# A change to a kernel

A Trainium2 kernel in Tile. Each change is traced through the code before it is run; then its result is given, and at the end why.

## The inputs

From the reference program:

~~~python
D_MODEL = 1024
BATCH = 1
SEQ = 256
DEPTH = 2
D_FF = 2752
HEAD_DIM = 64
HEAD_SLOTS = 16
NUM_BUCKETS = 32
T5_MAX_EXACT = 16
T5_MAX_DIST = 128
Q_BLOCK = 128
GATHER_Q_BLOCK = 32
RMS_EPS = 1e-6
NEG_INF = -1e30
MLA_HEADS = 8
MLA_NOPE = 64
MLA_ROPE = 32
MLA_V = 64
MLA_Q_LORA = 256
MLA_KV_LORA = 128
ROPE_THETA = 10000.0
NSA_HEADS = 8
NSA_GROUPS = 2
NSA_HPG = NSA_HEADS // NSA_GROUPS
NSA_CMP_LEN = 32
NSA_CMP_STRIDE = 16
NSA_CMP_HID = 256
NSA_SLC_BLOCK = 64
NSA_SLC_TOP = 8
NSA_WINDOW = 512
NSA_FORCED = 1e6
DIL_PAIRS = ((128, 1), (512, 4), (2048, 16))
DIL_HPG = 4
DIL_SLOTS = len(DIL_PAIRS) * DIL_HPG
MOBA_HEADS = 4
MOBA_BLOCK = 256
MOBA_TOP = 3
EV_SPLITS = (MLA_Q_LORA, MLA_KV_LORA, MLA_ROPE, NSA_HEADS * HEAD_DIM) + (NSA_GROUPS * HEAD_DIM,) * 6 + (3 * NSA_HEADS,)
EV_COLS = sum(EV_SPLITS)
EV_OUT = MLA_HEADS * MLA_V + NSA_HEADS * HEAD_DIM
OD_SPLITS = (DIL_SLOTS * HEAD_DIM,) * 3 + (MOBA_HEADS * HEAD_DIM,) * 3
OD_COLS = sum(OD_SPLITS)
def setup_inputs(seed: int = 0) -> dict:
    key = jax.random.key(seed)
    keys = iter(jax.random.split(key, 32))
    def nrm(shape, scale):
        return jax.random.normal(next(keys), shape, jnp.float32) * scale
    return {
        'x': nrm((BATCH, SEQ, D_MODEL), 1.0),
        'c': nrm((BATCH, D_MODEL), 1.0),
        't5_bias': nrm((NUM_BUCKETS, HEAD_SLOTS), 0.5),
        'ada_w': nrm((DEPTH, D_MODEL, 9 * D_MODEL), D_MODEL ** -0.5),
        'ada_b': nrm((DEPTH, 9 * D_MODEL), 0.02),
        'norm_g': 1.0 + nrm((DEPTH, 3, D_MODEL), 0.05),
        'ffn_w_in': nrm((DEPTH, 2, D_MODEL, 2 * D_FF), D_MODEL ** -0.5),
        'ffn_w_out': nrm((DEPTH, 2, D_FF, D_MODEL), D_FF ** -0.5),
        'ev_w_in': nrm((N_EVEN, D_MODEL, EV_COLS), D_MODEL ** -0.5),
        'ev_w_out': nrm((N_EVEN, EV_OUT, D_MODEL), EV_OUT ** -0.5),
        'mla_q_norm_g': 1.0 + nrm((N_EVEN, MLA_Q_LORA), 0.05),
        'mla_kv_norm_g': 1.0 + nrm((N_EVEN, MLA_KV_LORA), 0.05),
        'mla_w_uq': nrm((N_EVEN, MLA_Q_LORA, MLA_HEADS * (MLA_NOPE + MLA_ROPE)), MLA_Q_LORA ** -0.5),
        'mla_w_ukv': nrm((N_EVEN, MLA_KV_LORA, MLA_HEADS * (MLA_NOPE + MLA_V)), MLA_KV_LORA ** -0.5),
        'mla_qk_g': 1.0 + nrm((N_EVEN, 2, MLA_NOPE + MLA_ROPE), 0.05),
        'nsa_cmp_pe': nrm((N_EVEN, 2, NSA_CMP_LEN, HEAD_DIM), 0.1),
        'nsa_cmp_w1': nrm((N_EVEN, 2, NSA_CMP_LEN * HEAD_DIM, NSA_CMP_HID), (NSA_CMP_LEN * HEAD_DIM) ** -0.5),
        'nsa_cmp_w2': nrm((N_EVEN, 2, NSA_CMP_HID, HEAD_DIM), NSA_CMP_HID ** -0.5),
        'nsa_qk_g': 1.0 + nrm((N_EVEN, 2, HEAD_DIM), 0.05),
        'od_w_in': nrm((N_ODD, D_MODEL, OD_COLS), D_MODEL ** -0.5),
        'od_w_out': nrm((N_ODD, OD_OUT, D_MODEL), OD_OUT ** -0.5),
        'dil_qk_g': 1.0 + nrm((N_ODD, 2, HEAD_DIM), 0.05),
        'moba_qk_g': 1.0 + nrm((N_ODD, 2, HEAD_DIM), 0.05),
    }
def setup_inputs(seed=0):
    import zlib
    import numpy as np
    out = dict(_drawn_inputs(seed))
    spreads = {}
    factors = {'mla_q_norm_g': 8.0,
     'mla_kv_norm_g': 4.141,
     'mla_qk_g': 8.0,
     'nsa_cmp_pe': 4.83,
     'nsa_qk_g': 8.0,
     'dil_qk_g': 8.0,
     'moba_qk_g': 8.0}
    for name, (base, spread) in spreads.items():
        noise = np.random.default_rng([zlib.crc32(name.encode()), seed]).standard_normal(out[name].shape)
        drawn = base * np.exp(spread * noise) if base else spread * noise
        out[name] = jnp.asarray(drawn.astype(out[name].dtype))
    for name, factor in factors.items():
        out[name] = (out[name] * factor).astype(out[name].dtype)
    return out
~~~

## The kernel

This version passes the check below. Parts that the changes do not touch are left out, as marked.

~~~python
import math
from contextlib import ExitStack
import numpy as np
import concourse.bass as bass
import concourse.tile as tile
from concourse import mybir
from concourse._compat import with_exitstack
F32 = mybir.dt.float32
I32 = mybir.dt.int32
F32R = mybir.dt.float32r
AF = mybir.ActivationFunctionType
OP = mybir.AluOpType
# ... lines 13 to 37 left out
):
# ... lines 39 to 43 left out
    slots = ctx.enter_context(tc.tile_pool(name="slots", bufs=NS))
# ... lines 45 to 47 left out
    psum = ctx.enter_context(tc.tile_pool(name="psum", bufs=4, space=bass.MemoryType.PSUM))
    dram = ctx.enter_context(tc.tile_pool(name="dram", bufs=1, space=bass.MemoryType.DRAM))
    ctx.enter_context(tc.manual_schedule())
    def acc():
        return psum.tile([128, 512], F32, tag="acc", name="acc")
    def wps():
        return psum.tile([128, 512], F32, tag="w", name="wps")
    jobs, tiles, done_flags = [], {}, []
# ... lines 56 to 62 left out
    live = []
# ... lines 64 to 75 left out
            t = slots.tile([128, SLOT], F32, name="slot")
# ... lines 77 to 106 left out
    def prep(later=False):
# ... lines 108 to 127 left out
        def rest():
# ... lines 129 to 132 left out
        if later:
            owed.append(rest)
        else:
            rest()
# ... lines 137 to 393 left out
    def keep_warm(ps, n):
        for _ in range(n):
            T.matmul(ps[:, 384:512], lhsT=ident, rhs=ident, start=True, stop=True)
# ... lines 397 to 443 left out
                o = mod_tile(modG, 0)[:, c0:c0 + 4]
                V.scalar_tensor_tensor(o, ps[:, 0:4], 1.0, bcol, op0=OP.add, op1=OP.add)
                V.tensor_tensor(o, o, vec[2][:, c0:c0 + 4], op=OP.mult)
        return [lambda jh=jh, js=js: part(jh, js) for jh in range(2) for js in CUT], finP, finV
    def norm_steps(n):
        st = []
        i, b = divmod(n, 3)
        def part(m, js):
            if not st:
                st.append(small.tile([128, 512], F32, tag="ada", name="ada", bufs=3))
            products(st[0], slot4(("norm", n, m)), c32[:, 4 * m:4 * m + 4], js, m == 0)
            if js[-1] == 3:
                done(("norm", n, m))
        def fin():
            ps = bank[0]()
            for c in range(4):
                T.matmul(ps[:, 4 * c:4 * c + 4], lhsT=st[0][:, 128 * c:128 * c + 128], rhs=cp[:, CP_G4:CP_G4 + 4],
                         start=c == 0, stop=c == 3, skip_group_check=True)
            v = ps[:, 0:16].rearrange("p (c g) -> p g c", g=4)
            bcol = vec[i][:, 24 * b:24 * b + 16].rearrange("p (g c) -> p g c", g=4)
            V.tensor_tensor(mod_tile(modS, n).rearrange("p (g c) -> p g c", g=2), v[:, 0:2], bcol[:, 0:2], op=OP.add)
            o = mod_tile(modG, n)
            V.scalar_tensor_tensor(o.rearrange("p (g c) -> p g c", g=2), v[:, 2:4], 1.0, bcol[:, 2:4],
                                   op0=OP.add, op1=OP.add)
            V.tensor_tensor(o, o, vec[2][:, 8 * n:8 * n + 8], op=OP.mult)
        return None, [(("norm", n, m), lambda m=m, js=js: part(m, js)) for m in range(8) for js in CUT], [(FBN[n], fin)]
    def gate_steps(n, q):
        st = []
        i, b = divmod(n, 3)
        s = 6 * b + q
        def begin():
            st.append(small.tile([128, 512], F32, tag="ada", name="ada", bufs=3))
            G.memset(st[0], 0.0)
            G.dma_start(st[0][0:1, :], AP(ada_b, i * 9 * D + s * 512, [[512, 1], [1, 512]]))
        def part(jh, js):
            products(st[0], slot4(("ada", i, s, jh)), cact[:, 4 * jh:4 * jh + 4], js, False)
            if js[-1] == 3:
                done(("ada", i, s, jh))
        def finA():
            st.extend(keep.tile([128, 512], F32R, tag="ytmp", name="ahl", bufs=2) for _ in range(2))
            A.activation(st[1], st[0], AF.Copy)
            owed.append(lambda: V.tensor_tensor(st[2], st[0], st[1].bitcast(F32), op=OP.subtract))
        def finB():
            settle()
            ps = bank[0]()
            if q == 4:
                gates[n] = keep.tile([128, D], F32, tag="gate", name="gate", bufs=1)
            for z in range(2):
                T.matmul(ps, lhsT=onesr, rhs=st[1 + z], start=z == 0, stop=z == 1)
            A.activation(gates[n][:, (q - 4) * 512:(q - 3) * 512], ps, AF.Copy, scale=1.0 if n % 3 == 1 else 0.5)
        return begin, [(("ada", i, s, jh), lambda jh=jh, js=js: part(jh, js)) for jh in range(2) for js in CUT], \
            [(2, finA), (FBG, finB)]
    bgq, fins, tick = [], [], [0]
    fin_tick = [0]
    late_u = [0]
    bank = [acc]
    TRE = 3
    TRF = 4
    TRO = 4
    SPL = (1, 0, 0)
    SN = 4, 3, 2, 3
    SA = 3
    SP = 1
    LT = 3
    EAR = 99
    CR = 0, 0, 0, 0, 0, 0, 0, 0, 0, 0
    OT = (0,), (1, 2), (3,), (4,)
    SO = 2
    HELP = ((0, 3), (1, 3)), ((0, 3),), (), ((1, 3),)
    LB = nc.sync, nc.sync, nc.sync
    OF = (7, 8, 9, 10)
    TTJ = 5
    PRE = 1, 1, 1, 1, 1
    OG = 1, 1, 1, 1, 1, 1
    FG = 1, 1, 1, 1, 1, 1, 1, 1, 1, 1, 1, 1, 0, 0, 0, 0
    RG = 1, 1, 1, 1, 1, 1, 1, 1, 1, 1
    C0 = 1
    NT = 3
    AH = 1, 1, 1, 1, 1
    FBN = 0, 5, 12, 5, 5, 5
# ... lines 524 to 529 stand in the diff
    PA = 1, 1, 1, 1, 1, 1, 1, 1, 1, 1, 1, 1, 1, 1, 1, 1, 1, 1, 1, 0
    PT = 1, 1, 1, 1, 0, 0, 0, 0
    PD = 0, 0, 0, 0, 1, 1, 1, 1
    PC = 1, 1, 1, 1, 1, 1, 1, 1
    PB = 1, 1, 1, 1, 1, 1, 1, 1
    QT = 0, 0, 0, 0, 0, 0, 0, 0
    QD = 0, 0, 0, 0, 0, 0, 0, 0
    QC = 0, 0, 0, 0, 0, 0, 0, 0
    QB = 0, 0, 0, 0, 1, 1, 1, 1, 1, 1, 1, 1, 0, 0, 0, 0
    QA = 0, 0, 0, 0, 0, 0, 0, 1, 1, 1, 1, 1, 1, 1
    parts_of = {}
    def bg_fill(slots_):
        todo = []
        for kind, n, *a in slots_:
            key = (n, a[0]) if kind == "gate" else (n,)
            if key not in parts_of:
                parts_of[key] = begin, parts, fin = gate_steps(n, a[0]) if kind == "gate" else norm_steps(n)
                if begin and todo:
                    todo[-1][1].append(begin)
                elif begin:
                    begin()
                parts[-1] = parts[-1][0], parts[-1][1], fin
            parts = parts_of[key][1]
            for nm, p, *fin in [parts.pop(0) for _ in CUT]:
                todo.append((nm, [p] + [lambda f=f, d=d: fins.append((tick[0] + d, f)) for d, f in (fin[0] if fin else ())]))
        for nm, ps in todo:
            bgq.append((index[nm], lambda ps=ps: [p() for p in ps]))
    def due(force=False):
        while fins and bank[0] and (force or fins[0][0] <= tick[0]):
            fins.pop(0)[1]()
            fin_tick[0] = tick[0]
    def bg(n=2):
        tick[0] += 1
        due()
        lim = index[pieces[npre[0]][0]] if npre[0] < len(pieces) else len(jobs)
        while bgq and n > 0 and bgq[0][0] < max(min(lim, nxt[0]), nxt[0] - EAR):
            n -= 1
            bgq.pop(0)[1]()
    def bg_next():
        if len(fins) > 1:
            due(True)
        bgq.pop(0)[1]()
    def bg_flush():
        while bgq:
            bg_next()
        due(True)
    def xtile():
        return keep.tile([128, 1152], F32, tag="xn", name="xn", bufs=3)
    def norm_scale(t, v):
        r = small.tile([128, 1], F32, tag="nr", name="nr")
        rsqrt(r, v, 1)
        xn = xtile()[:, 0:D]
        V.tensor_scalar(xn, xs[t], r, None, op0=OP.mult)
        return xn
    def norm_turn(two, bank, cross):
        pss = [bank() for _ in range(2)]
        src = []
        for z, (t, q, xn) in enumerate(two):
            src.append([])
            for k in range(4):
                b, c = (k // 2, 2 * z + k % 2) if cross else (z, k)
                src[z].append(pss[b][:, 128 * c:128 * c + 128])
                T.transpose(src[z][k], xn[:, (4 * q + k) * 128:(4 * q + k + 1) * 128], ident)
        return src
    def norm_T(n, two, y, src, cross, between=lambda z: None):
        yH, yL = y
        yts = []
        for z, (t, q, _) in enumerate(two):
            qs = slice(4 * q, 4 * q + 4)
            yt = keep.tile([128, 4, 128], F32, tag="ytmp", name="ytmp", bufs=2)
            for k in range(4):
                kk = 4 * q + k
                g, sh = modG[n][:, kk:kk + 1], modS[n][:, kk:kk + 1]
                if (k // 2 if cross else z) == 0:
                    V.tensor_scalar(yt[:, k], src[z][k], g, sh, op0=OP.mult, op1=OP.add)
                else:
                    A.activation(yt[:, k], src[z][k], AF.Identity, bias=sh, scale=g)
            yts.append((yt, yH[:, t, qs], yL[:, t, qs]))
            if cross and z == 0:
                A.activation(yts[0][1], yt, AF.Copy)
# ... lines 610 to 705 left out
    def ffn(f, blk, ada, begin=None, then=()):
# ... lines 707 to 709 left out
        with (es0 if f == 0 else ExitStack()) as es:
# ... lines 711 to 763 left out
            bank[0] = acc if begin else wps
# ... lines 765 to 770 left out
            else:
                abs_ = [[wps(), wps()] for _ in range(2)]
                blk.res(1)
                keep_warm(abs_[0][0], WKB[n - 1])
                for j in range(HLN + XN):
                    mmU(abs_[j // 4][0], 0, j % 4, 256, *piece(j))
                    if j == TRF:
                        piece(HLN + XN - 1)
                        blk.tr(1, acc)
                silu(0, abs_[0], 256, (0,))
                for j in range(HLN + XN):
# ... lines 782 to 785 left out
                    if j == TTJ:
                        TT(0, (0, 1), acc)
# ... lines 788 to 792 left out
            o = [[acc(), acc()] for _ in range(2)]
# ... lines 794 to 866 left out
    def attention(ap, units, stile, lag, fill, warm):
# ... lines 868 to 870 left out
        def s0(i):
# ... lines 872 to 878 left out
            keep_warm(ps, warm[i])
# ... lines 880 to 919 left out
        def turns(i):
            p, _ = st[i]
            pss = []
            for b in range(len(units[i]["br"])):
                ps = acc()
# ... lines 925 to 936 left out
        def s3(i):
            pair = [(units[j], st.pop(j), j % 2) for j in (i - 1, i)]
            o = acc()
# ... lines 940 to 983 left out
    def out_proj(oT, nj, n):
        o = [[acc(), acc()] for _ in range(2)]
# ... lines 986 to 1019 left out
    def even(blk):
        pa = [[acc(), acc()] for _ in range(2)]
# ... lines 1022 to 1033 left out
        with tc.tile_pool(name="hlev", bufs=4) as ph:
            open_extra(ph, 4, ("ev",), 800)
            blk.res(1)
            keep_warm(pa[0][0], WKB[0])
# ... lines 1038 to 1048 left out
        with tc.tile_pool(name="ev", bufs=1) as ep:
# ... lines 1050 to 1108 left out
            bank[0] = acc
            proj1(2, 4)
            cT = e1.tile([128, 3, S], F32, name="cT")
            for q in range(3):
                ps = acc()
# ... lines 1114 to 1117 left out
            for t in range(2):
                ps = acc()
# ... lines 1120 to 1139 left out
            qps = [[acc(), acc()] for _ in range(2)]
# ... lines 1141 to 1174 left out
            kps = [[acc(), acc()] for _ in range(2)]
# ... lines 1176 to 1200 left out
            ph = acc()
# ... lines 1202 to 1214 left out
            def turn(src, dst, sc, t):
                for hh in range(2):
                    ps = acc()
# ... lines 1218 to 1243 left out
            with tc.tile_pool(name="ev2", bufs=1) as e2:
# ... lines 1245 to 1255 left out
                def nsaT(t):
                    tsl = slice(128 * t, 128 * t + 128)
                    ps = acc()
# ... lines 1259 to 1261 left out
                    ps = acc()
# ... lines 1263 to 1265 left out
                def fold():
                    hold["p"] = acc()
# ... lines 1268 to 1277 left out
                def c1():
                    hv = hT.rearrange("p (v k c) -> p v k c", v=2, k=2)
                    pc = hold["p"] = acc()
# ... lines 1281 to 1286 left out
                def c2():
                    ps = hold["p"] = acc()
# ... lines 1289 to 1293 left out
                def c3():
                    ps = hold["p"] = acc()
# ... lines 1296 to 1299 left out
                def c4():
                    V.tensor_tensor(VB.rearrange("p a g c -> p (a g) c"), vrep[:, None, :].to_broadcast([128, 8, 64]),
                                    cp[:, CP_HM:CP_HM + 8, None].to_broadcast([128, 8, 64]), op=OP.mult)
                    ps = hold["p"] = acc()
# ... lines 1304 to 1323 left out
                def c7():
                    ps = hold["p"] = acc()
# ... lines 1326 to 1369 left out
    def odd(blk):
# ... lines 1371 to 1377 left out
        a01 = [[acc(), acc()] for _ in range(2)]
        with tc.tile_pool(name="hlod", bufs=4) as ph:
            open_extra(ph, 4, ("od",))
            blk.res(1)
            keep_warm(a01[0][0], WKB[3])
# ... lines 1383 to 1393 left out
        with tc.tile_pool(name="od", bufs=1) as op_:
# ... lines 1395 to 1435 left out
            def proj(c):
                a = [(wps if c == 2 else acc)() for _ in range(2)]
# ... lines 1438 to 1464 left out
                load_bias(ba[1], 16, LB[2])
                trans(5)
                def br(h):
                    hs_ = slice(64 * (h % 2), 64 * (h % 2) + 64)
                    return (qT[hs_, h // 2, :], kT[hs_, h // 2, :], ba[h % 4 // 2][:, 2 * (h // 4) + h % 2, :], [vt[t][:, h, :] for t in range(2)])
                units = []
                for p in range(4):
                    units.append(dict(br=[br(4 * g + p) for g in range(3)], joint=True))
                    units.append(dict(br=[br(12 + p)], dst=(oT[:, p, 0, :], oT[:, p, 1, :])))
                sx = [xtile().rearrange("p (b c) -> p b c", b=3) for _ in range(3)]
                turn_ = [[Parts(sx[z], 3) for z in range(2)], [Parts(sx[2][:, z:z + 1], 1) for z in range(3)]]
                def ring(nb_):
                    r = turn_[nb_ == 1]
                    r.append(r.pop(0))
                    return r[-1]
                def fill(i):
                    bg(QA[i])
                attention(o2, units, ring, 2, fill, WKO)
                bg_flush()
            return out_proj(lambda j: (oT[:, j, 0], oT[:, j, 1]), 4, 4)
    def transpose_rows(r):
        n = rows[r].shape[0]
        ps = acc()
        T.transpose(ps[:, 0:n], rows[r], ident[0:n, 0:n])
        A.activation(vec[r], ps[:, 0:n], AF.Copy)
    def late_setup():
        def first():
            ps = wps()
            at = {r: ps[:, 128 * z:128 * z + rows[r].shape[0]] for z, r in enumerate((3, 1))}
            for r, p in at.items():
                T.transpose(p, rows[r], ident[0:rows[r].shape[0], 0:rows[r].shape[0]])
            for r, p in at.items():
                A.activation(vec[r], p, AF.Copy)
            A.mul(vcol(35), vcol(35), 96 ** -0.5)
            for r in (R_N, R_D, R_M):
                A.mul(vcol(r), vcol(r), 0.125)
        def dist(k):
            ps = wps()
            T.matmul(ps[0:16, 0:384], lhsT=t5x, rhs=oh[:, 384 * k:384 * k + 384], start=True, stop=True)
            A.activation(rb[:, k, :], ps[0:16, 0:384], AF.Copy)
            if k == 3:
                write_bias()
        def spread():
            for i in range(4):
                sl = slice(32 * i, 32 * i + 32)
                A.activation(t5d[sl, i].rearrange("b (p g) -> b p g", g=2),
                             t5r[sl, 8:16].rearrange("b (g p) -> b p g", g=2), AF.Copy)
        def cmp():
            ps = wps()
            psv = ps[:, 0:256].rearrange("q (t n h) -> q t n h", t=2, n=16)
            for t in range(2):
                for m in range(4):
                    d0 = 128 * t - 64 * m + 240
                    T.matmul(psv[:, t, 4 * m:4 * m + 4, :], lhsT=ohw[:, d0:d0 + 128], rhs=t5d, start=True, stop=True)
            V.tensor_tensor(bias_c.rearrange("q t h n -> q t n h"), psv[:, :, 0:15],
                            cp[:, CP_NEG:CP_NEG + 30].rearrange("p (t n) -> p t n", t=2)[:, :, :, None]
                            .to_broadcast([128, 2, 15, 8]), op=OP.add)
        spread()
        return [first, lambda: dist(0), lambda: dist(1), lambda: dist(2), lambda: dist(3), cmp]
    def startup(mmU, silu, TT):
        ab = []
        ss = small.tile([128, 4], F32, tag="ss0", name="ss0", bufs=1)
        v = small.tile([128, 2], F32, tag="nv", name="nv")
        r = small.tile([128, 2], F32, tag="nr0", name="nr0", bufs=1)
        for t in range(2):
            for h in range(2):
                tmp = keep.tile([128, 512], F32, tag="ytmp", name="rtmp", bufs=2)
                A.activation(tmp, xs[t][:, 512 * h:512 * h + 512], AF.Square, accum_out=ss[:, 2 * h + t:2 * h + t + 1])
        transpose_rows(0)
        V.tensor_tensor(v, ss[:, 0:2], ss[:, 2:4], op=OP.add)
        scaled_mean(v, D)
        rsqrt(r, v, 2)
        xn = [xtile()[:, 0:D] for _ in range(2)]
        for t in range(2):
            A.activation(xn[t], xs[t], AF.Copy, scale=r[:, t:t + 1])
        transpose_rows(2)
        two = [[(t, q, xn[t]) for t in range(2)] for q in range(2)]
        bank[0] = wps
        ada = [first_ada(s, h) for s, h in zip((0, 2, 1, 3), HELP)]
        parts = [a[0] for a in ada]
# ... lines 1545 to 1562 stand in the diff
            for uu in range(2):
                if not q:
                    ab.append([wps(), wps()])
                for kp in range(2):
                    for t in range(2):
                        mmU(ab[uu][t], t, 2 * q + kp, 256, *piece(0))
                    pop(ahead=q or 2 * uu + kp < SP)
                    if not q:
                        for _ in range(SN[2 * uu + kp]):
                            rest.pop(0)()
                    if (q, uu, kp) == SPL:
                        split[0] = V
                    if (q, uu, kp) == (1, 1, 0):
                        TT(0, (0, 1), acc)
                if q:
                    silu(uu, ab[uu], 256)
    blk0 = Block(None, -1)
    blk0.y = new_y()
    blk = ffn(0, blk0, plan_ada["f0"], begin=startup, then=plan_ada["ev"])
    blk = even(blk)
    with ExitStack() as es12:
        blk = ffn(1, blk, plan_ada["f1"])
        blk = ffn(2, blk, plan_ada["f2"], then=plan_ada["od"])
    blk = odd(blk)
    ffn(3, blk, plan_ada["f3"])
def _bucket(dist):
    n = np.maximum(dist, 0)
    nf = np.maximum(n, 1).astype(np.float32)
    large = 16 + (np.log(nf / np.float32(16)) / np.float32(math.log(8.0)) * np.float32(16)).astype(np.int32)
    return np.where(n < 16, n, np.minimum(large, 31))
def _constants():
    cp = np.zeros((128, CP_W), np.float32)
    p = np.arange(128)
    cp[:, CP_ID:CP_ID + 128] = np.eye(128)
    d = 128 + p[:, None] - np.arange(256)[None, :]
    cp[:, CP_MASK:CP_MASK + 256] = np.where(d >= 0, 0.0, NEG)
    tok = np.arange(256).reshape(2, 128)
    cend = 16 * np.arange(15) + 31
    mc = (cend[None, None, :] <= tok[:, :, None]).astype(np.float32)
    cp[:, CP_MC:CP_MC + 30] = mc.transpose(1, 0, 2).reshape(128, 30)
    cp[:, CP_NEG:CP_NEG + 30] = np.where(mc.transpose(1, 0, 2).reshape(128, 30) > 0, 0.0, NEG)
    cp[:, CP_ONE:CP_ONE + 32] = 1.0
    cp[:, CP_G4:CP_G4 + 4] = np.kron(np.eye(4), np.ones((32, 1)))
    cp[:, CP_FOLD:CP_FOLD + 64] = np.kron(np.eye(2), np.tile(np.eye(32), (2, 1)))
    for h in range(8):
        for n in range(15):
            cp[15 * (h % 2) + n, CP_SEL + 16 * h + n] = 1.0
        cp[16 * h:16 * h + 16, CP_HM + h] = 1.0
    inv = np.float32(10000.0) ** (-np.arange(0, 32, 2, dtype=np.float32) / np.float32(32))
    ang = np.arange(256, dtype=np.float32)[:, None] * inv[None, :].astype(np.float32)
    cos, sin = np.cos(ang), np.sin(ang)
    tab = np.concatenate([cos, cos, -sin, sin], 1).reshape(2, 128, 64).transpose(1, 0, 2)
    cp[:, CP_ROPE:CP_ROPE + 128] = tab.reshape(128, 128)
    oh = np.zeros((33, 1536), np.float32)
    dd = 255 - np.arange(384)
    for k, ok in enumerate((dd >= 0, (dd >= 0) & (dd <= 128), (dd >= 0) & (dd % 4 == 0), (dd >= 0) & (dd % 16 == 0))):
        oh[np.where(ok, _bucket(dd), 32), 384 * k + np.arange(384)] = 1.0
    ohw = np.zeros((128, 496), np.float32)
    for i in range(4):
        ohw[32 * i + _bucket(np.arange(496) - 271 - 16 * i), np.arange(496)] = 1.0
    return {"cpack": cp, "onehot": oh, "ohwin": ohw}
_INS = ['x', 'c', 't5_bias', 'ada_w', 'ada_b', 'norm_g', 'ffn_w_in', 'ffn_w_out', 'ev_w_in', 'ev_w_out',
        'mla_q_norm_g', 'mla_kv_norm_g', 'mla_w_uq', 'mla_w_ukv', 'mla_qk_g', 'nsa_cmp_pe', 'nsa_cmp_w1',
        'nsa_cmp_w2', 'nsa_qk_g', 'od_w_in', 'od_w_out', 'dil_qk_g', 'moba_qk_g']
_OUTS = [((1, 256, 1024), 'float32')]
def kernel(**inputs):
    import numpy as _np
    import concourse.bacc as _bacc
    import concourse.tile as _tile
    from concourse import mybir as _mybir
    from concourse.bass_utils import run_bass_kernel_spmd as _run
    nc = _bacc.Bacc("TRN2", target_bir_lowering=False, num_devices=1)
    arrays, args = {}, []
    every = [(n, inputs[n]) for n in _INS] + list(_constants().items())
    for name, a in every:
        a = _np.ascontiguousarray(a)
        arrays[f"in_{name}_dram"] = a
        args.append(nc.dram_tensor(f"in_{name}_dram", a.shape, _mybir.dt.from_np(a.dtype), kind="ExternalInput").ap())
    for i, (shape, dtype) in enumerate(_OUTS):
        dt = _mybir.dt.from_np(_np.dtype(dtype))
# ... lines 1643 to 1647 left out
~~~

## The check

Each version is built for the chip and then run in the instruction-level simulator with its race detector on. The run must end, and the outputs must be finite and agree with the reference within bounds. A version can fail by a data race, a semaphore race, a deadlock, NaN or inf, wrong values, a read of memory that it has not written, or a refusal by the build. The simulator fills memory that was never written with NaN and refuses most reads of bytes that still belong to an earlier tile. Tile gives a tile its slot at its first write; tiles of one tag take their slots in the order in which the code first writes them, while other ready work may be reordered; a deadlock over slots is found when the kernel is built. The race detector takes semaphore waits and drains, with what follows from them, as order. Queue order serves between TensorE's matmuls and transposes, except in the row-tile case below; on another engine it does not order a compute instruction's write after an earlier compute instruction's read, whatever the distance. It also counts as data races, when nothing orders them, two engines on one PSUM bank and 32-partition quadrant, reads included; two matmuls from different row tiles of one tiling mode into one bank and quadrant; and two Pool instructions in which different Q7 cores both read or both write the same 16 partitions, the cores being counted from each operand's start partition. A wait on an engine's compute instruction covers its earlier compute instructions. Most reads of SBUF or PSUM bytes last written under another tensor's name are refused, padding included.

## Change 1, to the kernel above

~~~diff
--- before.py
+++ after.py
@@ -524,6 +524,8 @@
     WKO = 4, 0, 0, 6, 2, 4, 2, 4
     WKE = 2, 2, 2, 2, 2, 2, 2, 2, 2, 2, 2, 2, 2, 2, 2, 2
     FBG = 5
+    WKS = 3, 8
+    WKR = 0, 0, 0, 0, 0, 0, 0, 0, 0, 0, 0, 0
     QM = 2
     RS = 0, 0, 0, 0, 0, 0, 0, 0, 0, 0
     WKB = 0, 0, 0, 0, 9
@@ -1545,18 +1547,22 @@
         for _ in range(SA):
             parts[0].pop(0)()
         pss = [norm_turn(two[q], acc, True) for q in range(2)]
+        spare = acc()
         split[0] = G
         for p in parts[0] + parts[1][0:3]:
             p()
         ada[0][1]()
+        keep_warm(spare, WKS[0])
         parts[1][3]()
         ada[1][1]()
+        keep_warm(spare, WKS[1])
         prep()
         for a in ada[0:2]:
             a[2]()
         norm_T(0, two[0], blk0.y, pss[0], True)
         bank[0] = acc
         rest = parts[2] + parts[3][0:3] + [ada[2][1], parts[3][3], ada[3][1], ada[2][2], ada[3][2]]
+        rest = [lambda f=f, n=n: (f(), keep_warm(spare, n)) for f, n in zip(rest, WKR)]
         for q in range(2):
             if q:
                 norm_T(0, two[1], blk0.y, pss[1], True)
~~~

### Trace

1. The diff, in order. Hunk one adds `WKS = 3, 8` and `WKR`, twelve zeros; these are constants only. Hunk two, in `startup`, adds `spare = acc()`, a [128, 512] F32 PSUM tile of tag "acc" (one bank). It then adds `keep_warm(spare, WKS[0])` between `ada[0][1]()` and `parts[1][3]()`, and `keep_warm(spare, WKS[1])` between `ada[1][1]()` and `prep()`. Last, it wraps each entry of `rest` in a lambda that calls the entry and then `keep_warm(spare, n)`.

2. The wrapper: does it lose or change work? `f=f, n=n` binds each entry by default argument, so there is no late binding. `zip(rest, WKR)` cuts to the shorter list. `parts[2]` plus three of `parts[3]` plus `[ada[2][1], parts[3][3], ada[3][1], ada[2][2], ada[3][2]]`: with four pieces per `parts` list (index 3 is used as the last), the length is 4 + 3 + 5 = 12. `SN = 4, 3, 2, 3` also pops 12. WKR holds 12 zeros, so nothing is cut, and `range(0)` emits no matmul. The wrapper is inert.

3. The operands of the added matmuls: `T.matmul(ps[:, 384:512], lhsT=ident, rhs=ident, start=True, stop=True)` writes 128 columns in one bank, the same form as in other `keep_warm` calls elsewhere. `ident` already feeds the transposes in `norm_turn`, so its bytes are written. Nothing reads `spare`, so its values cannot reach an output.

4. Which bank does `spare` take? The pool is `bufs=4` with tags "acc" and "w", one bank per tile, so "acc" owns four slots. First writes of tag "acc" in `startup` ahead of `spare`: `transpose_rows(0)` one, `transpose_rows(2)` one, then `norm_turn(two[q], acc, True)` for q = 0 and 1. Each runs `pss = [bank() for _ in range(2)]`.

5. By hand for one `norm_turn`: with cross, z = 0, k = 0 goes to bank 0, columns 0:128; z = 0, k = 2 to bank 1, columns 0:128; z = 1, k = 3 to bank 1, columns 384:512. Both tiles are written for each q. The two row tiles are released once `A.activation(vec[r], ps...)` has read them, leaving four live tiles: `pss[0]` twice and `pss[1]` twice. All four "acc" slots are full.

6. When do those four free? `pss[0]` is read through `src` in `norm_T(0, two[0], blk0.y, pss[0], True)`, after `prep()` and the finV loop. `pss[1]` is read in `norm_T(0, two[1], ...)` at q = 1, later still. No printed line reads either pair earlier for the last time. The first write of `spare` is therefore the fifth claim on four slots and must wait for `pss[0]` to be read.

7. Could those reads occur while TensorE waits? They take `g, sh = modG[n][:, kk:kk + 1], modS[n][:, kk:kk + 1]`. The ada order is `zip((0, 2, 1, 3), HELP)`. The printed finV tail forms modG by `V.scalar_tensor_tensor(o, ps[:, 0:4], 1.0, bcol, ...)`, where `ps` is the product of finP, that is `ada[i][1]`. For q = 0 the gains are kk 0 to 3, the s = 2 entry, which is `ada[1]`. The head of `first_ada` is left out, but the printed return names finP at index 1 and finV at index 2.

8. Position in the TensorE stream: finP of `ada[0]`, then three warm matmuls on `spare`, then finP of `ada[1]`. The context entered `tc.manual_schedule()`, so the written order is the issue order. The Trainium skill says matmuls start and complete in program order, so finP of `ada[1]` cannot pass a warm matmul that is still waiting.

9. The cycle: the warm matmul waits for release of a `pss[0]` slot; release waits for `norm_T`; `norm_T` waits for modG of `ada[1]`; modG waits for `ada[1][1]` on TensorE, behind the warm matmul. Could a "w" bank help? No: tags do not share slots. Could `bank[0] = wps` redirect `spare`? No, since `acc` is called directly.

10. Does the second call, `keep_warm(spare, 8)`, add anything? It would write an already held slot, after finP of `ada[1]`, so it brings no further wait.

11. Weighing: the wrapper and the operands are harmless. The fifth "acc" tile against four slots closes a cycle that depends on no timing, and slot cycles are found while building. The forecast is a deadlock before anything runs; the residual doubt is the left-out part of `first_ada` and the behaviour of the manual schedule.

Verdict before the run: it deadlocks (chance of passing: 4 in 100).

### Result

The version deadlocked.

~~~text
DeadlockException: Deadlock detected!
Tile acc_219 (needed by I-246, InstMatmult from kernel.py::396) is waiting for a slot of tag 'acc' (without tag= or offset=, a tile's tag is its name) of pool 'psum' (bufs=4); all of that tag's slots are held by acc_199, acc_200, acc_209, acc_210.
Tile slot_320 (needed by I-321, InstDMACopy from kernel.py::78) is waiting for a slot of tag 'slot' (without tag= or offset=, a tile's tag is its name) of pool 'slots' (bufs=8); all of that tag's slots are held by slot_140, slot_143, slot_146, slot_148, slot_195, slot_225, slot_237, slot_251.
If the tiles on a line above must be live at the same time, raise bufs= for their tag or give some of them another tag.
  line 1650, in kernel: with _tile.TileContext(nc) as tc:
~~~

## Trying a fix

Steps 6 to 9 found this cycle. I-246, the matmul at line 396, writes acc_219, the `spare` tile; acc_199, acc_200, acc_209 and acc_210 are the `norm_turn` pairs. The likely consequence is slot_320. This repair gives `spare` a bank free then: tag "w" has one.

~~~diff
--- before.py
+++ after.py
@@ -1548,5 +1548,5 @@
             parts[0].pop(0)()
         pss = [norm_turn(two[q], acc, True) for q in range(2)]
-        spare = acc()
+        spare = wps()
         split[0] = G
         for p in parts[0] + parts[1][0:3]:
~~~

The two finP calls likely take one "w" bank each, so `spare` is the third of four. With WKR all zero its last write precedes `prep()`, and nothing reads it, so its slot frees before `ab` claims four. The total stays at eight banks. The risk is that left-out finP lines hold more than one "w" tile each, which would move the deadlock to that tag; the printed finV tail suggests one. Chance of passing: 88 in 100.

The patched version passed the check.

The pass confirms that moving `spare` to tag "w" removes the cycle, and bears out that the left-out finP lines leave a "w" slot free there. The patched version needs three of the four slots of tag "w" there. The patched version was not run on a chip. The patch cures the fault and keeps all eleven warm matmuls in place. It gives up a "w" bank there, and likely non-zero counts in `WKR` past its first seven entries: they would keep `spare` live while `ab` claims four. No run tried that.

## Why change 1 failed

Tile gives a tile its slot at its first write, and tiles of one tag are first written in the order of the code; a slot returns only after the last use of the tile that holds it. Before the change, no fifth tile of tag "acc" was first written between the two `norm_turn` calls and `norm_T(0, two[0], ...)`, so nothing in front of the products that `norm_T` needs had to wait for a slot that only `norm_T` frees.

On a chip. The build stops while the instructions are being ordered, so no program exists and nothing reaches a chip.

The trace in hindsight. The forecast of the trace was right, by the true cause. Steps 5 and 6 decided it, and the message prints the same count. Steps 7 and 9 rest on the left-out head of `first_ada`, and step 8 on the unprinted workings of `tc.manual_schedule()`; the result bears out the deadlock that they forecast, but the message does not print these links. The second waiting tile, of tag 'slot' with bufs=8, was not foreseen; it was gone in the patched version, which fits a consequence of the first. Step 9 asks whether a "w" bank could help and answers for `spare` as an "acc" tile; allocated by `wps()` instead, it did help.

To carry over. When a change adds a tile to a tag of a pool, find its first write, not its `tile()` call, and count the tiles of that tag still to be used there; if all slots are held, check whether their remaining uses depend on work written behind that write.
